# Decoder layer: windowed attention, linear recurrence, routed experts, final norm

A Trainium2 kernel in raw Bass, and a series of changes to it. Each change is traced through the code, then its result is given.

The kernel takes 1032 tokens, 1024 of a prompt and 8 of decoding, as nine tiles of up to 128 rows through attention and a recurrence, an output projection, a router that picks two of 32 experts, the experts and a final norm. Each engine has its own instruction stream with loops over tiles, feature blocks or expert units, and many buffers have two slots, indexed by `p`. Semaphores order the streams: a producing instruction adds to one with `then_inc`, and the consumer waits for a count built from its loop index. On VectorE the class `Order` counts increments of `dq`, so that `step` means one increment followed by a wait for all counted so far. GpSimd scatters the row numbers of routed tokens into `rowlist`, gathers expert inputs from `xtab` and spreads expert outputs into `ypair` by indirect DMA.

## The inputs

The reference program's inputs, by name, type and shape:

~~~text
x_prompt: float32 [1, 1024, 1024]
x_sample: float32 [8, 1, 1024]
cache_k_win: float32 [1, 8, 128, 2, 64]
cache_v_win: float32 [1, 8, 128, 2, 64]
state_conv: float32 [1, 8, 3, 512]
state_lru_h: float32 [1, 8, 512]
ln1_g: float32 [1, 1024]
w_in: float32 [1, 1024, 1792]
w_conv: float32 [1, 4, 512]
b_conv: float32 [1, 512]
w_rg_a: float32 [1, 8, 64, 64]
b_rg_a: float32 [1, 512]
w_rg_x: float32 [1, 8, 64, 64]
b_rg_x: float32 [1, 512]
lru_lambda: float32 [1, 512]
attn_sinks: float32 [1, 8]
gn_attn: float32 [1, 512]
gn_lru: float32 [1, 512]
w_out: float32 [1, 1024, 1024]
ln2_g: float32 [1, 1024]
w_router_grp: float32 [1, 1024, 4]
b_router_grp: float32 [1, 4]
w_router_exp: float32 [1, 1024, 32]
b_router_exp: float32 [1, 32]
w_exp_gate: float32 [1, 4, 8, 1024, 256]
w_exp_up: float32 [1, 4, 8, 1024, 256]
w_exp_down: float32 [1, 4, 8, 256, 1024]
final_g: float32 [1024]
~~~

## The kernel

This version passes the check below. Parts that the changes do not touch are left out, as marked.

~~~python
from contextlib import ExitStack
import numpy as np
import concourse.bass as bass
from concourse import mybir
F32 = mybir.dt.float32
BF16 = mybir.dt.bfloat16
I32 = mybir.dt.int32
U32 = mybir.dt.uint32
ALU = mybir.AluOpType
ACT = mybir.ActivationFunctionType
AX_X = mybir.AxisListType.X
ds = bass.ds
P = 128
D_MODEL = 1024
KD = D_MODEL // P
SEQ = 1024
NDEC = 8
TOKENS = SEQ + NDEC
NPT = SEQ // P
NT = NPT + 1
HEAD_DIM = 64
N_HEADS = 8
N_KV = 2
WINDOW = 128
ATTN = N_HEADS * HEAD_DIM
KV = N_KV * HEAD_DIM
QKV = ATTN + 2 * KV
LRU = D_MODEL - ATTN
NFT = LRU // P
CONV = 4
CHUNK = TOKENS // 3
PAST_LEN = 2048
N_GROUPS = 4
N_PER_GROUP = 8
NE = N_GROUPS * N_PER_GROUP
NR = N_GROUPS + NE
D_EXPERT = D_MODEL // 4
KF = D_EXPERT // P
TOPK = 2
CAP = P
MAXC = -(-TOKENS // CAP)
MAXV = TOPK * TOKENS // CAP
EPS = 1e-6
MASKED = -1e30
NOROW = 1 << 20
GELU_C = 0.7978845608028654
GELU_A = 0.044715
C_W, C_B, C_BA, C_BX, C_LAM, C_GN, C_ST, C_H0 = 0, 4, 5, 6, 7, 8, 9, 33
C_N = 41
O_XS, O_HS, O_XL, O_HL, O_N = 0, 8, 16, 19, 20
K_ID, K_UP, K_MASK, K_CS, K_THR, K_IE, K_IV, K_VALID = 0, 128, 256, 1280, 1856, 1864, 1896, 1912
K_N = 1912 + NT
class Order:
    def __init__(self, eng, sem):
        self.eng, self.sem, self.base, self.n = eng, sem, 0, 0
    def did(self, instruction):
        instruction.then_inc(self.sem, 1)
        self.n += 1
    def wait(self):
        self.eng.wait_ge(self.sem, self.base + self.n)
    def step(self, instruction):
        self.did(instruction)
        self.wait()
    def at(self, base):
        self.base, self.n = base, 0
def build(nc, a):
    xtab = nc.dram_tensor("xtab", (NT * P, D_MODEL), F32).ap()
    ypair = nc.dram_tensor("ypair", (TOPK * TOKENS, D_MODEL), F32).ap()
    rowlist = nc.dram_tensor("rowlist", (CAP * NE * MAXC, 2), I32).ap()
    vnew = nc.dram_tensor("vnew", (NDEC, KV), F32).ap()
    with ExitStack() as ctx:
        def sb(name, shape, dt=F32):
            return ctx.enter_context(nc.sbuf_tensor(name, shape, dt))
        def sem(name):
            return ctx.enter_context(nc.semaphore(name))
        class Region:
            def __init__(self, name, words):
                self.t, self.words, self.at = sb(name, [P, words]), words, 0
            def cut(self, *shape):
                n = int(np.prod(shape))
                v = self.t[:, self.at:self.at + n]
                self.at += n
                assert self.at <= self.words, (self.at, self.words)
                if len(shape) == 2:
                    v = v.rearrange("p (a b) -> p a b", a=shape[0])
                if len(shape) == 3:
                    v = v.rearrange("p (a b c) -> p a b c", a=shape[0], b=shape[1])
                return v
            def phase(self, at=0):
                self.at = at
        PS = ctx.enter_context(nc.psum_tensor("PS", [P, 8, 512], F32))
# ... lines 92 to 113 left out
        RA = Region("RA", KD * NT * P)
# ... lines 115 to 117 left out
        RB = Region("RB", KD * NT * P)
        mT_all = RB.cut(KD, NT * P)
        RB.phase(NFT * NT * P)
        PT = RB.cut(4, 512)
        t1 = RB.cut(ATTN + KV)
        t2 = RB.cut(ATTN + KV)
        WXP = KD * D_EXPERT * 2 + KF * D_MODEL
        RC = Region("RC", KD * D_MODEL)
# ... lines 126 to 131 left out
        RE = Region("RE", 9900)
# ... lines 133 to 146 left out
        RD = Region("RD", 9240)
        E = RD.cut(4, 512)
# ... lines 149 to 195 left out
        M = RD.cut(NE)
# ... lines 197 to 215 left out
        gfb = RD.cut(D_MODEL)
        junk = sb("junk", [P, D_MODEL], BF16)
        idxg = sb("idxg", [P, 8], U32)
        idxp = sb("idxp", [P, 8], U32)
        idxs = sb("idxs", [P, 2, 2], U32)
        pays = sb("pays", [P, 2, 4], I32)
        lists = sb("lists", [P, NE * MAXC, 2], I32)
        pidg = sb("pidg", [P, 2, 1], I32)
        pids = sb("pids", [P, 2, 1], I32)
        vtab = sb("vtab", [1, 2 * MAXV + 2], I32)
        names = """cst_in par_in wqkv_in mem0 x_sq x_var x_rstd xT_ps xs_ok xTall_ok s_ps nmax_ok exp_ok es_ok
        qkv_ps u_ok v_ok pt_ps pta_ok ptd_ok o_ps rot_ok qkT_ps qz_ok kT_ok attn_ok aT_ps aT_ok
        ssa_ok drv_ok expl_ok diag_ok rbc_ps rbc_ok xl_ps yg_ps gt_ps xl_ok conv_ok y_ok gate_ok s_ok y2_ok inn_ok th_ok
        sqrt_ok lru_ok sqb_ok sqacc_ok cp_ok pre_in vnew_out vnew_in sa_q sa_s sa_e sa_sx sa_n sa_pt sa_pte sa_pv sa_m sa_sq
        ss_ps ssl_ok varal_ok ral_ok smo_out kwin_out vwin_out kv_dec wout_in op_ps x2_ok ss2_ok var2_ok rs2_ok xn_ok
        xT2_ps xT2a_ok xT2d_ok r_ps lgx_ok ege_ok top_ok eexp_ok M_ok rk_ps idx_ok pay_ok lists_init lists_in mts_ok
        cnt_ok vtab_ok passed xgT_ps xga_ok xgd_ok gu_ps th2_ok h_ok hT_ps hTa_ok y_ps yoa_ok yod_ok pidg_ok pids_ok
        x3_ok ss3_ok var3_ok rs3_ok ob_ok gm0 dq aq pq g_free x3a gf_in""".split()
        S = {n: sem(n) for n in names}
        x_in = [sem("x_in0"), sem("x_in1")]
        x_in2 = [sem("x_in2_0"), sem("x_in2_1")]
        wxy_in = [sem("wxy_in0"), sem("wxy_in1")]
        xt_out = [sem("xt_out0"), sem("xt_out1")]
        scat = [sem("scat0"), sem("scat1")]
        wexp_in = [sem("wexp_in0"), sem("wexp_in1")]
        xg_in = [sem("xg_in0"), sem("xg_in1")]
        yo_out = [sem("yo_out0"), sem("yo_out1")]
        yp_in = [sem("yp_in0"), sem("yp_in1")]
        o_out = [sem("o_out0"), sem("o_out1")]
        block = ctx.enter_context(nc.Block())
        def w(eng, name, value):
            eng.wait_ge(S[name], value)
        def alone(eng):
            eng.sem_inc(S["passed"], 1)
        @block.sync
        def _(sp):
            def load_x(t, p, rows, sems):
                sp.dma_start(xin[0:rows, p, :], a["x"][ds(t * P, rows), :]).then_inc(sems[p], 16)
            sp.dma_start(cst[:, :], a["cst"]).then_inc(S["cst_in"], 16)
            load_x(0, 0, P, x_in)
# ... lines 256 to 258 left out
            sp.dma_start(sinkb[:, :], a["sinks"].partition_broadcast(P)).then_inc(S["par_in"], 16)
            sp.dma_start(brb[:, :], a["b_router"].partition_broadcast(P)).then_inc(S["par_in"], 16)
            sp.dma_start(wqkv, a["wqkv"]).then_inc(S["wqkv_in"], 16)
            load_x(1, 1, P, x_in)
            sp.dma_start(a["s_k"][:, 0:WINDOW - 1, :], a["cache_k"][:, 1:WINDOW, :]).then_inc(S["kv_dec"], 16)
            sp.dma_start(a["s_v"][:, 0:WINDOW - 1, :], a["cache_v"][:, 1:WINDOW, :]).then_inc(S["kv_dec"], 16)
            sp.dma_start(a["s_c"], a["conv_old"][:, 1:CONV - 1, :]).then_inc(S["kv_dec"], 16)
            def reload_x(t, p, rows):
                w(sp, "xT_ps", 2 * t - 2)
                alone(sp)
                w(sp, "x_sq", t - 1)
                load_x(t, p, rows, x_in)
            with sp.Fori(0, 3) as j:
                reload_x(2 * j + 2, 0, P)
                reload_x(2 * j + 3, 1, P)
            reload_x(8, 0, NDEC)
            def load_wxy(f, p):
                sp.dma_start(wxy[p], a["wxy"][f]).then_inc(wxy_in[p], 16)
                sp.dma_start(wgate[:, p, :], a["wgate"][f]).then_inc(wxy_in[p], 16)
# ... lines 278 to 281 left out
            sp.dma_start(a["p_k"], rot[:, 1, ATTN:]).then_inc(S["kwin_out"], 16)
            sp.dma_start(a["p_v"], v_all[:, NPT, :]).then_inc(S["kwin_out"], 16)
            sp.dma_start(a["s_k"][:, WINDOW - 1, :], rot[0:NDEC, 0, ATTN:]).then_inc(S["kwin_out"], 16)
            sp.dma_start(a["s_v"][:, WINDOW - 1, :], v_all[0:NDEC, NT, :]).then_inc(S["kwin_out"], 16)
            sp.dma_start(vnew, v_all[0:NDEC, NT, :]).then_inc(S["vnew_out"], 16)
            w(sp, "vnew_out", 16)
# ... lines 288 to 298 left out
            w(sp, "lru_ok", NFT)
            sp.dma_start(a["rec"], smo[:, :, :]).then_inc(S["smo_out"], 16)
            w(sp, "aT_ps", NPT)
            w(sp, "ss_ps", 1)
# ... lines 303 to 309 left out
            def step3(t, p, rows):
                w(sp, "xn_ok", t + 1)
                sp.dma_start(xtab[ds(t * P, P), :], xn[:, p, :]).then_inc(xt_out[p], 16)
                if rows:
                    w(sp, "x2_ok", 2 * t + 2)
                    load_x(t + 2, p, rows, x_in2)
# ... lines 316 to 337 left out
            def load_y(t, p, rows):
                sp.dma_start(yp[0:rows, p, :], ypair[ds(2 * t * P, 2 * rows), :].rearrange("(q two) d -> q (two d)", two=2))\
                  .then_inc(yp_in[p], 16)
# ... lines 341 to 343 left out
            def store_y(t, p, rows):
                w(sp, "ob_ok", t + 1)
                sp.dma_start(a["y"][ds(t * P, rows), :], ob[0:rows, p, :]).then_inc(o_out[p], 16)
            def step5(t, p, rows):
                w(sp, "x3_ok", t + 1)
                load_y(t + 2, p, rows)
                store_y(t, p, P)
# ... lines 351 to 353 left out
            step5(6, 0, NDEC)
            store_y(7, 1, P)
            store_y(8, 0, NDEC)
            sp.wait_ge(o_out[0], 16 * 5)
            sp.wait_ge(o_out[1], 16 * 4)
            w(sp, "kwin_out", 64)
            w(sp, "kv_dec", 48)
            w(sp, "smo_out", 16)
            w(sp, "vnew_in", 16)
        @block.gpsimd
        def _(pool):
            pool.memset(mhalf[:, :], -0.5).then_inc(S["mem0"], 1)
            pool.memset(ones[:, :], 1.0).then_inc(S["mem0"], 1)
            pool.memset(stat[:, :, :], 1.0).then_inc(S["mem0"], 1)
            pool.memset(qz, 0.0).then_inc(S["mem0"], 1)
            pool.memset(kT_all[:, 0:P], 0.0).then_inc(S["mem0"], 1)
            pool.memset(v_all[:, 0, :], 0.0).then_inc(S["mem0"], 1)
            pool.memset(mT_all[:, 0:NFT, SEQ:], 0.0).then_inc(S["mem0"], 1)
            pool.memset(lists[:, :, :], NOROW).then_inc(S["gm0"], 1)
            pool.wait_ge(S["gm0"], 1)
            pool.dma_start(rowlist.rearrange("(p n) c -> p n c", p=CAP), lists[:, :, :]).then_inc(S["lists_init"], 16)
            def root(out, var, sem):
                nc.gpsimd.tensor_tensor(out, var, mhalf[:, 0:1], ALU.pow).then_inc(S[sem], 1)
            w(pool, "mem0", 7)
            def tile1(t, p):
                w(pool, "xs_ok", 2 * t + 2)
                nc.gpsimd.tensor_copy(xT_all[:, :, ds(t * P, P)], xs[:, p]).then_inc(S["xTall_ok"], 1)
                w(pool, "x_var", t + 1)
                root(rsx[:, ds(t, 1)], varx[:, ds(t, 1)], "x_rstd")
            tile1(0, 0)
            with pool.Fori(0, 4) as j:
                tile1(2 * j + 1, 1)
                tile1(2 * j + 2, 0)
            w(pool, "aT_ps", NPT)
            w(pool, "qkT_ps", 2 * NT)
            w(pool, "attn_ok", NPT)
            w(pool, "ssa_ok", NPT)
            w(pool, "rbc_ps", 1)
            pool.memset(sqacc, 0.0).then_inc(S["pq"], 1)
            with pool.Fori(0, NFT) as f:
                w(pool, "y2_ok", f + 1)
                alone(pool)
                nc.gpsimd.tensor_scalar(inn, inn, GELU_A, 1.0, ALU.mult, ALU.add).then_inc(S["pq"], 1)
                w(pool, "pq", 2 * f + 2)
                nc.gpsimd.tensor_tensor(inn, inn, yb, ALU.mult).then_inc(S["inn_ok"], 1)
                w(pool, "sqb_ok", f + 1)
                nc.gpsimd.tensor_tensor(sqacc, sqacc, sqb, ALU.add).then_inc(S["pq"], 1)
                w(pool, "pq", 2 * f + 3)
            pool.memset(junk[:, 0:2], 0.0).then_inc(S["sqacc_ok"], 1)
            w(pool, "varal_ok", 1)
            nc.gpsimd.tensor_tensor(ral, val, mhalf[:, 0:1].to_broadcast([P, NT]), ALU.pow).then_inc(S["ral_ok"], 1)
            nc.gpsimd.tensor_tensor(val2[:, 1, :], val2[:, 0, :], mhalf[:, 0:1].to_broadcast([P, NT]), ALU.pow)\
              .then_inc(S["ral_ok"], 1)
            def stage(t, p):
                if not isinstance(t, int) or t >= 2:
                    w(pool, "op_ps", 2 * t - 2)
                nc.gpsimd.tensor_copy(mTs[:, p], mT_all[:, :, ds(t * P, P)]).then_inc(S["mts_ok"], 1)
            def root2(t):
                w(pool, "var2_ok", t + 1)
                root(rs2[:, ds(t, 1)], var2[:, ds(t, 1)], "rs2_ok")
            def scatter(t, p, rows):
                w(pool, "idx_ok", t + 1)
                nc.gpsimd.tensor_copy(pays[:, p, :], payload[:, ds(t, 1), :].rearrange("q o c -> q (o c)"))\
                  .then_inc(S["pay_ok"], 1)
                w(pool, "pay_ok", t + 1)
                alone(pool)
                for k in range(TOPK):
                    pool.indirect_dma_start(rowlist, bass.IndirectOffsetOnAxis(idxs[0:rows, p, k:k + 1], 0),
                                            pays[0:rows, p, 2 * k:2 * k + 2], None).then_inc(scat[p], 16)
            def scatter_done(p, rounds):
                pool.wait_ge(scat[p], 32 * rounds)
            w(pool, "ss_ps", 1)
# ... lines 426 to 448 left out
            scatter_done(0, 5)
            pool.dma_start(lists[:, :, :], rowlist.rearrange("(p n) c -> p n c", p=CAP)).then_inc(S["lists_in"], 16)
            for p in range(2):
                pool.wait_ge(xt_out[p], 16 * (5 - p))
            w(pool, "idx_ok", NT)
            w(pool, "cnt_ok", 1)
            pool.memset(xg, 0.0).then_inc(S["gm0"], 1)
            pool.wait_ge(S["gm0"], 2)
            w(pool, "lists_in", 16)
            def gather(n, col, p):
                if not (isinstance(n, int) and n < 2):
                    w(pool, "xgT_ps", 2 * n - 2)
                nc.gpsimd.tensor_copy(pidg[:, p, :], lists[:, ds(col, 1), 0]).then_inc(S["pidg_ok"], 1)
                w(pool, "pidg_ok", n + 1)
                alone(pool)
                pool.indirect_dma_start(xg[:, p, :], None, xtab,
                                        bass.IndirectOffsetOnAxis(pidg[:, p, :].bitcast(U32), 0),
                                        bounds_check=TOKENS - 1, oob_is_err=False).then_inc(xg_in[p], 16)
            def spread(n, col, p, rounds):
                if not (isinstance(rounds, int) and rounds == 0):
                    pool.wait_ge(yo_out[p], 16 * rounds)
                nc.gpsimd.tensor_copy(pids[:, p, :], lists[:, ds(col, 1), 1]).then_inc(S["pids_ok"], 1)
                w(pool, "pids_ok", n + 1)
                w(pool, "yoa_ok", n + 1)
                w(pool, "yod_ok", n + 1)
                alone(pool)
                pool.indirect_dma_start(ypair, bass.IndirectOffsetOnAxis(pids[:, p, :].bitcast(U32), 0),
                                        yo[:, p, :], None,
                                        bounds_check=TOPK * TOKENS - 1, oob_is_err=False).then_inc(yo_out[p], 16)
            gather(0, 0, 0)
            gather(1, MAXC, 1)
            with pool.Fori(0, NE // 2 - 1) as j:
                for p in range(2):
                    gather(2 * j + p + 2, (2 * j + p + 2) * MAXC, p)
                    spread(2 * j + p, (2 * j + p) * MAXC, p, j)
            for p in range(2):
                spread(NE - 2 + p, (NE - 2 + p) * MAXC, p, NE // 2 - 1)
            for p in range(2):
                pool.wait_ge(yo_out[p], 16 * (NE // 2))
            w(pool, "vtab_ok", 1)
            nv = pool.value_load(vtab[0:1, 2 * MAXV:2 * MAXV + 1], min_val=0, max_val=MAXV)
            with pool.If(nv > 0):
                with pool.Fori(0, nv) as v:
                    col = pool.value_load(vtab[0:1, ds(v + MAXV, 1)], min_val=0, max_val=NE * MAXC - 1)
                    w(pool, "xgT_ps", 2 * v + 2 * NE)
                    gather(v + NE, col, 0)
                    spread(v + NE, col, 0, v + NE // 2)
                    pool.wait_ge(yo_out[0], 16 * v + 16 * (NE // 2 + 1))
                w(pool, "vtab_ok", 1)
            pool.memset(junk[:, 0:2], 0.0).then_inc(S["g_free"], 1)
            with pool.Fori(0, NT) as t:
                w(pool, "var3_ok", t + 1)
                root(rs3[:, ds(t, 1)], ss3[:, ds(t, 1)], "rs3_ok")
        @block.scalar
        def _(act):
            A = nc.scalar.activation
# ... lines 505 to 507 left out
            def step1(t, p, rounds, att):
# ... lines 509 to 534 left out
                A(u_sb[:, 0:ATTN], PS[:, 4, :], ACT.Copy, scale=rsx[:, ds(t, 1)])
                A(u_sb[:, ATTN:], PS[:, 5, 0:KV], ACT.Copy, scale=rsx[:, ds(t, 1)]).then_inc(S["u_ok"], 1)
                A(v_all[:, ds(t + 1, 1), :], PS[:, 5, KV:2 * KV].rearrange("q (o c) -> q o c", o=1), ACT.Copy,
                  scale=rsx[:, ds(t, 1)]).then_inc(S["v_ok"], 1)
# ... lines 539 to 562 left out
            with act.Fori(0, NFT) as f:
# ... lines 564 to 574 left out
                w(act, "pq", 2 * f + 1)
                A(inn, yb, ACT.Square).then_inc(S["y2_ok"], 1)
                w(act, "inn_ok", f + 1)
                A(inn, inn, ACT.Tanh, scale=GELU_C).then_inc(S["th_ok"], 1)
                w(act, "s_ok", f + 1)
                A(sqh, trs, ACT.Sqrt).then_inc(S["sqrt_ok"], 1)
                w(act, "lru_ok", f + 1)
                A(sqb, yb, ACT.Square).then_inc(S["sqb_ok"], 1)
            w(act, "sa_s", 1 + 8 + 1)
            A(saS[0:8, :], saS[0:8, :], ACT.Exp)
# ... lines 585 to 587 left out
            def step3(t, p, rounds):
                w(act, "x2_ok", 2 * t + 2)
                w(act, "ss2_ok", t)
                A(junk[:, :], x2_all[:, ds(t, 1), :].rearrange("q o c -> q (o c)"), ACT.Square,
                  accum_out=ss2[:, ds(t, 1)]).then_inc(S["ss2_ok"], 1)
                w(act, "xT2_ps", 2 * t + 1)
                A(xT2[:, 0:4, :], PS[:, 4, :].rearrange("q (a c) -> q a c", a=4), ACT.Copy).then_inc(S["xT2a_ok"], 1)
                w(act, "lgx_ok", t + 1)
                A(eg, lg[:, 0:4], ACT.Exp, bias=sc[:, 0:1], accum_out=sc[:, 1:2]).then_inc(S["ege_ok"], 1)
                w(act, "top_ok", t + 1)
                A(sc[:, 3:4], toe[:, 1:2], ACT.Exp, bias=sc[:, 2:3]).then_inc(S["eexp_ok"], 1)
            with act.Fori(0, NT) as t:
                step3(t, 0, 0)
            def unit_x(n, p):
                w(act, "xgT_ps", 2 * n + 1)
                A(xgT[:, p, 0:4, :], PS[:, 0, :].rearrange("q (a c) -> q a c", a=4), ACT.Copy).then_inc(S["xga_ok"], 1)
            def unit_h(n, p):
                w(act, "gu_ps", n + 1)
                A(hh[:, p, :], PS[:, 2 + p, 0:D_EXPERT], ACT.Tanh, scale=0.5).then_inc(S["th2_ok"], 1)
                w(act, "hT_ps", n + 1)
                A(hT[:, p, :, :], PS[:, 4, 0:2 * P].rearrange("q (a c) -> q a c", a=2), ACT.Copy).then_inc(S["hTa_ok"], 1)
            def unit_y(n, p, rounds):
                if not (isinstance(rounds, int) and rounds == 0):
                    act.wait_ge(yo_out[p], 16 * rounds)
                w(act, "y_ps", 2 * n + 1)
                A(yo[:, p, 0:512], PS[:, 5, :], ACT.Copy).then_inc(S["yoa_ok"], 1)
            w(act, "cnt_ok", 1)
            unit_x(0, 0)
# ... lines 616 to 641 left out
        def _(dve):
            V = nc.vector
            dq = Order(dve, S["dq"])
            def bc(ap, n):
                return ap.rearrange("q (m o) -> q m o", o=1).to_broadcast([P, ap.shape[-1], n])
# ... lines 647 to 651 left out
            dq.step(V.tensor_scalar(z_, lam, -1.0, None, ALU.mult))
            V.tensor_tensor(e_, z_, lam, ALU.max).then_inc(S["expl_ok"], 1)
            w(dve, "drv_ok", 1)
            dq.step(V.tensor_scalar(z_, e_, 2.0, None, ALU.add))
# ... lines 656 to 667 left out
            def step1(t, p, att, mask):
# ... lines 669 to 672 left out
                if att:
                    for q in range(4):
# ... lines 675 to 678 left out
                        dq.did(V.reduce_max(mx[:, 2 * q:2 * q + 2], E[:, q, :].rearrange("q (a c) -> q a c", a=2), AX_X))
                    dq.wait()
                    dq.step(V.tensor_tensor(mx, mx, sinkb[:, :], ALU.max))
                    V.tensor_tensor(dsink, sinkb[:, :], mx, ALU.subtract)
# ... lines 683 to 801 left out
            dq.step(V.reduce_max(sa_mx[0:8, :], s3, AX_X))
            V.tensor_scalar(sa_mx[0:8, :], sa_mx[0:8, :], sinkc[:, :], None, ALU.max).then_inc(S["sa_s"], 1)
            w(dve, "sa_s", 9)
            def bc8(ap):
                return ap.rearrange("q (m o) -> q m o", o=1).to_broadcast([8, NDEC, P])
# ... lines 807 to 815 left out
            for lo in range(2):
                half = slice(64 * lo, 64 * lo + 64)
                dq.did(V.tensor_copy(saT[half], PS[half, 3, 0:64].rearrange("q (b t two) -> q t b two", two=2, b=NDEC)[:, :, :, lo]))
            dq.wait()
            for lo in range(2):
                half = slice(64 * lo, 64 * lo + 64)
                V.tensor_tensor(mT_all[half, 0:NFT, SEQ:TOKENS], saT[half],
                                gna[half, :].rearrange("q (m o) -> q m o", o=1).to_broadcast([64, NFT, NDEC]), ALU.mult)\
                    .then_inc(S["sa_m"], 1)
            w(dve, "ss_ps", 1)
            dq.did(V.tensor_copy(ssl[:, 0:NPT], PS[:, 4, 0:NPT]))
            dq.did(V.tensor_copy(ssl[0:8, NPT:NT], PS[0:8, 4, NPT:NT]))
            dq.step(V.tensor_copy(ssa[0:8, NPT:NT], PS[0:8, 4, 16:17]))
            V.tensor_scalar(val, ssa, 1.0 / ATTN, EPS, ALU.mult, ALU.add)
            V.tensor_scalar(val2[:, 0, :], ssl, 1.0 / LRU, EPS, ALU.mult, ALU.add).then_inc(S["varal_ok"], 1)
            dq.step(V.memset(cnt, 0.0))
            dq.step(V.memset(lg, -3e38))
            w(dve, "ral_ok", 2)
            w(dve, "pre_in", 16)
            def x2_half(t, p, n, rounds):
                if n == 0:
                    dve.wait_ge(x_in2[p], 16 * rounds)
                cols = slice(512 * n, 512 * n + 512)
                w(dve, "op_ps", 2 * t + n + 1)
                w(dve, "x2_ok", 2 * t + n)
                dq.step(V.scalar_tensor_tensor(x2t, PS[:, 2 * n, :], ral[:, ds(t, 1)], xin[:, p, cols], ALU.mult, ALU.add))
                V.scalar_tensor_tensor(x2_all[:, ds(t, 1), cols].rearrange("q o c -> q (o c)"), PS[:, 2 * n + 1, :],
                                       val2[:, 1, ds(t, 1)], x2t, ALU.mult, ALU.add).then_inc(S["x2_ok"], 1)
            def norm2(t, p, rounds):
                w(dve, "ss2_ok", t + 1)
                V.tensor_scalar(var2[:, ds(t, 1)], ss2[:, ds(t, 1)], 1.0 / D_MODEL, EPS, ALU.mult, ALU.add)\
                    .then_inc(S["var2_ok"], 1)
                w(dve, "rs2_ok", t + 1)
                if not (isinstance(rounds, int) and rounds == 0):
                    dve.wait_ge(xt_out[p], 16 * rounds)
                V.scalar_tensor_tensor(xn[:, p, :], x2_all[:, ds(t, 1), :].rearrange("q o c -> q (o c)"), rs2[:, ds(t, 1)],
                                       g2b, ALU.mult, ALU.mult).then_inc(S["xn_ok"], 1)
            def route(t):
                w(dve, "xT2_ps", 2 * t + 2)
                V.tensor_copy(xT2[:, 4:8, :], PS[:, 5, :].rearrange("q (a c) -> q a c", a=4)).then_inc(S["xT2d_ok"], 1)
                w(dve, "r_ps", t + 1)
                w(dve, "idx_ok", t)
                dq.did(V.tensor_tensor(lg[:, 0:4], PS[:, 6, 0:4], brb[:, 0:4], ALU.add))
                dq.did(V.tensor_tensor(le, PS[:, 6, 4:NR], brb[:, 4:NR], ALU.add))
                dq.wait()
                alone(dve)
                dq.did(V.max(top, lg))
                dq.wait()
                alone(dve)
                dq.did(V.max_index(idxg[:, :], top, lg))
                V.tensor_scalar(sc[:, 0:1], top[:, 0:1], -1.0, None, ALU.mult).then_inc(S["lgx_ok"], 1)
                dq.wait()
                dq.step(V.tensor_copy(sc[:, 4:5], idxg[:, 0:1]))
                dq.step(V.tensor_scalar(ohg, cst[:, K_IE:K_IE + 4], sc[:, 4:5], None, ALU.is_equal))
                dq.step(V.tensor_tensor(lem, le.rearrange("q (g e) -> q e g", g=N_GROUPS),
                                        ohg.rearrange("q (o g) -> q o g", o=1).to_broadcast([P, N_PER_GROUP, N_GROUPS]), ALU.mult))
                dq.did(V.reduce_sum(les, lem, AX_X))
                dq.wait()
                alone(dve)
                dq.did(V.max(toe, les))
                dq.wait()
                alone(dve)
                dq.did(V.max_index(idxp[:, :], toe, les))
                V.tensor_scalar(sc[:, 2:3], toe[:, 0:1], -1.0, None, ALU.mult).then_inc(S["top_ok"], 1)
                dq.wait()
                dq.step(V.tensor_copy(rr[:, 0, :], idxp[:, 0:2]))
                dq.step(V.tensor_scalar(sc[:, 4:5], sc[:, 4:5], float(N_PER_GROUP), None, ALU.mult))
                dq.step(V.tensor_scalar(rr[:, 0, :], rr[:, 0, :], sc[:, 4:5], None, ALU.add))
                for k in range(TOPK):
                    dq.did(V.tensor_scalar(oh[:, k, :], cst[:, K_IE:K_IE + NE], rr[:, 0, k:k + 1], None, ALU.is_equal))
                dq.wait()
                dq.step(V.tensor_tensor(M, oh[:, 0, :], oh[:, 1, :], ALU.add))
                V.tensor_scalar(M, M, cst[:, ds(t + K_VALID, 1)], None, ALU.mult).then_inc(S["M_ok"], 1)
# ... lines 889 to 907 left out
            def place(t, p, rounds):
                if not (isinstance(rounds, int) and rounds == 0):
                    dve.wait_ge(scat[p], 32 * rounds)
                V.scalar_tensor_tensor(idxs[:, p, :], rr[:, 1, :], float(NE * MAXC), rr[:, 3, :], ALU.mult, ALU.add)\
                    .then_inc(S["idx_ok"], 1)
# ... lines 913 to 916 left out
            def step3(t, p, rounds):
                x2_half(t, p, 1, None)
                norm2(t, p, rounds[0])
                if rounds[1] is not None:
                    x2_half(t + 1, 1 - p, 0, rounds[1])
                route(t)
                place(t, p, rounds[0])
# ... lines 924 to 941 left out
            dq.did(V.reduce_sum(ev[:, 0, :], lev, AX_X))
            dq.wait()
            dq.step(V.reduce_sum(ev[:, 1, :], lex, AX_X))
            dq.step(V.tensor_tensor(ev[:, 1, :], cst[:, K_IV:K_IV + MAXV], ev[:, 1, :], ALU.subtract))
            dq.step(V.scalar_tensor_tensor(ev[:, 1, :], ev[:, 0, :], float(MAXC), ev[:, 1, :], ALU.mult, ALU.add))
            dq.step(V.tensor_scalar(ev[:, 1, :], ev[:, 1, :], 1.0, None, ALU.add))
            V.tensor_copy(vtab[:, 0:2 * MAXV], ev[0:1].rearrange("q a c -> q (a c)"))
            V.tensor_copy(vtab[:, 2 * MAXV:2 * MAXV + 1], incl[0:1, NE - 1:NE]).then_inc(S["vtab_ok"], 1)
            w(dve, "vtab_ok", 1)
            for p in range(2):
                dve.wait_ge(xt_out[p], 16 * (5 - p))
            w(dve, "op_ps", 2 * NT)
            V.memset(thrq, 0.0).then_inc(S["cnt_ok"], 1)
            def unit_x(n, p):
                w(dve, "xgT_ps", 2 * n + 2)
                V.tensor_copy(xgT[:, p, 4:8, :], PS[:, 1, :].rearrange("q (a c) -> q a c", a=4)).then_inc(S["xgd_ok"], 1)
            def unit_h(n, p):
                w(dve, "th2_ok", n + 1)
                dq.step(V.scalar_tensor_tensor(hh[:, p, :], hh[:, p, :], 1.0, PS[:, 2 + p, 0:D_EXPERT], ALU.add, ALU.mult))
                V.scalar_tensor_tensor(hh[:, p, :], hh[:, p, :], 0.5, PS[:, 2 + p, D_EXPERT:2 * D_EXPERT], ALU.mult, ALU.mult)\
                    .then_inc(S["h_ok"], 1)
            def unit_y(n, p, rounds):
                if not (isinstance(rounds, int) and rounds == 0):
                    dve.wait_ge(yo_out[p], 16 * rounds)
                w(dve, "y_ps", 2 * n + 2)
                V.tensor_copy(yo[:, p, 512:1024], PS[:, 6, :]).then_inc(S["yod_ok"], 1)
            base4 = dq.base + dq.n
            dq.at(base4)
# ... lines 970 to 992 left out
            def add_y(t, p, rounds, base):
                dve.wait_ge(yp_in[p], 16 * rounds)
                x2 = x2_all[:, ds(t, 1), :].rearrange("q o c -> q (o c)")
                V.scalar_tensor_tensor(x2, yp[:, p, 0:D_MODEL], comb[:, ds(t, 1), 0:1].rearrange("q o c -> q (o c)"), x2,
                                       ALU.mult, ALU.add).then_inc(S["x3a"], 1)
                w(dve, "x3a", t + 1)
                V.scalar_tensor_tensor(x2, yp[:, p, D_MODEL:], comb[:, ds(t, 1), 1:2].rearrange("q o c -> q (o c)"), x2,
                                       ALU.mult, ALU.add).then_inc(S["x3_ok"], 1)
            def finish(t, p, rounds):
                w(dve, "ss3_ok", t + 1)
                V.tensor_scalar(ss3[:, ds(t, 1)], ss3[:, ds(t, 1)], 1.0 / D_MODEL, EPS, ALU.mult, ALU.add)\
                    .then_inc(S["var3_ok"], 1)
                w(dve, "rs3_ok", t + 1)
                if not (isinstance(rounds, int) and rounds == 0):
                    dve.wait_ge(o_out[p], 16 * rounds)
                V.scalar_tensor_tensor(ob[:, p, :], x2_all[:, ds(t, 1), :].rearrange("q o c -> q (o c)"), rs3[:, ds(t, 1)],
                                       gfb, ALU.mult, ALU.mult).then_inc(S["ob_ok"], 1)
# ... lines 1010 to 1022 left out
        def _(pe):
            MM, TR = nc.tensor.matmul, nc.tensor.transpose
# ... lines 1025 to 1141 left out
            def op_half(t, p, n):
                if n == 0:
                    w(pe, "mts_ok", t + 1)
                if not isinstance(t, int) or t > 0:
                    w(pe, "x2_ok", 2 * t - 1 + n)
                for g in range(2):
                    for k in range(4):
                        o = MM(PS[:, 2 * n + g, :], mTs[:, p, 4 * g + k, :], wout[:, 4 * g + k, 512 * n:512 * n + 512],
                               start=(k == 0), stop=(k == 3))
                o.then_inc(S["op_ps"], 1)
            def xT2_(t, p):
                w(pe, "xn_ok", t + 1)
                for k in range(KD):
                    o = TR(PS[:, 4 + k // 4, (k % 4) * P:(k % 4 + 1) * P], xn[:, p, k * P:(k + 1) * P], ident)
                    if k % 4 == 3:
                        o.then_inc(S["xT2_ps"], 1)
            def router(t):
                w(pe, "xT2a_ok", t + 1)
                w(pe, "xT2d_ok", t + 1)
                for k in range(KD):
                    o = MM(PS[:, 6, 0:NR], xT2[:, k, :], wr[:, k, :], start=(k == 0), stop=(k == KD - 1))
                o.then_inc(S["r_ps"], 1)
            def ranks(t):
                w(pe, "M_ok", t + 1)
                MM(PS[:, 7, 0:NE], upper, M, start=True, stop=True)
                MM(PS[:, 7, NE:2 * NE], ones[:, :], M, start=True, stop=True).then_inc(S["rk_ps"], 1)
            def step3(t, p):
                op_half(t + 1, 1 - p, 0)
                xT2_(t, p)
                router(t)
                op_half(t + 1, 1 - p, 1)
                ranks(t)
# ... lines 1174 to 1182 left out
            def unit_x(n, p, rounds):
                pe.wait_ge(xg_in[p], 16 * rounds)
                if not (isinstance(n, int) and n == 0):
                    w(pe, "xga_ok", n)
                    w(pe, "xgd_ok", n)
                for k in range(KD):
                    o = TR(PS[:, k // 4, (k % 4) * P:(k % 4 + 1) * P], xg[:, p, k * P:(k + 1) * P], ident)
                    if k % 4 == 3:
                        o.then_inc(S["xgT_ps"], 1)
            def unit_gu(n, p, rounds):
                w(pe, "xga_ok", n + 1)
                w(pe, "xgd_ok", n + 1)
                pe.wait_ge(wexp_in[p], 16 * rounds)
                for k in range(KD):
                    o = MM(PS[:, 2 + p, :], xgT[:, p, k, :], wexp[p][:, k * 512:(k + 1) * 512], start=(k == 0), stop=(k == KD - 1))
                o.then_inc(S["gu_ps"], 1)
            def unit_hT(n, p):
                w(pe, "h_ok", n + 1)
                for k in range(KF):
                    o = TR(PS[:, 4, k * P:(k + 1) * P], hh[:, p, k * P:(k + 1) * P], ident)
                o.then_inc(S["hT_ps"], 1)
            def unit_y(n, p):
                w(pe, "hTa_ok", n + 1)
                if not (isinstance(n, int) and n == 0):
                    w(pe, "yoa_ok", n)
                    w(pe, "yod_ok", n)
                for half in range(2):
                    for k in range(KF):
                        o = MM(PS[:, 5 + half, :], hT[:, p, k, :],
                               wexp[p][:, KD * 512 + k * D_MODEL + half * 512:KD * 512 + k * D_MODEL + half * 512 + 512],
                               start=(k == 0), stop=(k == KF - 1))
                    o.then_inc(S["y_ps"], 1)
            unit_x(0, 0, 1)
            unit_gu(0, 0, 1)
# ... lines 1217 to 1233 left out
            with pe.If(nv > 0):
                with pe.Fori(0, nv) as v:
# ... lines 1236 to 1238 left out
                    unit_y(v + NE, 0)
                w(pe, "vtab_ok", 1)
def constants():
    c = np.zeros((P, K_N), np.float32)
    c[:, K_ID:K_ID + P] = np.eye(P)
    c[:, K_UP:K_UP + P] = np.triu(np.ones((P, P)), 1)
    r, k = np.arange(P)[:, None], np.arange(2 * P)[None, :]
    seen = (k > r) & (k <= r + P)
    for kind, ok in enumerate((seen & (k >= P), seen)):
        m = np.where(ok, 0.0, MASKED)
        c[:, K_MASK + 512 * kind:K_MASK + 512 * (kind + 1)] = np.concatenate([m, m], 1)
    inv = 10000.0 ** (-2.0 * np.arange(32) / HEAD_DIM)
    for t in range(NT):
        pos = t * P + np.arange(P) if t < NPT else np.full(P, PAST_LEN)
        ang = pos.astype(np.float32)[:, None] * inv.astype(np.float32)[None, :]
        c[:, K_CS + 64 * t:K_CS + 64 * t + 32] = np.cos(ang)
        c[:, K_CS + 64 * t + 32:K_CS + 64 * t + 64] = np.sin(ang)
    c[:, K_THR:K_THR + 8] = CAP * np.arange(1, 9)
    c[:, K_IE:K_IE + NE] = np.arange(NE)
    c[:, K_IV:K_IV + MAXV] = np.arange(MAXV)
    c[:, K_VALID:K_VALID + NT] = 1.0
    c[NDEC:, K_VALID + NPT] = 0.0
    tok = (np.arange(NT)[None, :] * P + np.arange(P)[:, None]).astype(np.int32)
    pay = np.stack([tok, 2 * tok, tok, 2 * tok + 1], -1).astype(np.int32)
    return c, pay
def layout(inputs):
    n = {k: np.asarray(v) for k, v in inputs.items()}
    pair = [0, 4, 1, 5, 2, 6, 3, 7]
    cst, pay = constants()
# ... lines 1268 to 1270 left out
    def tiles(m):
        return np.ascontiguousarray(m.reshape(-1, P, m.shape[1]).transpose(1, 0, 2))
# ... lines 1273 to 1279 left out
    def chan(v):
        return v.reshape(NFT, P, -1).transpose(1, 0, 2)
# ... lines 1282 to 1285 left out
    wo = n["w_out"][0]
    woa = wo[:ATTN].reshape(N_HEADS, HEAD_DIM, D_MODEL)[pair].reshape(ATTN, D_MODEL)
    wgu = np.concatenate([n["w_exp_gate"][0], n["w_exp_up"][0]], -1).reshape(NE, KD, P, 2 * D_EXPERT)
    wd = n["w_exp_down"][0].reshape(NE, KF, P, D_MODEL)
    wexp = np.concatenate([wgu.transpose(0, 2, 1, 3).reshape(NE, P, -1), wd.transpose(0, 2, 1, 3).reshape(NE, P, -1)], 2)
    ck, cv = n["cache_k_win"][0], n["cache_v_win"][0]
    out = {
        "x": np.concatenate([n["x_prompt"][0], n["x_sample"][:, 0]], 0),
        "cst": cst, "payload": pay, "g1": n["ln1_g"][0].reshape(KD, P).T, "gna": gna,
        "sinkc": n["attn_sinks"][0][pair][:, None], "sinks": n["attn_sinks"][0][pair], "chp": chp,
        "wr": tiles(np.concatenate([n["w_router_grp"][0], n["w_router_exp"][0]], 1)),
        "kTs": ck.reshape(NDEC, WINDOW, KV).transpose(2, 0, 1), "Vs": cv.reshape(NDEC, WINDOW, KV).transpose(1, 0, 2),
        "b_router": np.concatenate([n["b_router_grp"][0], n["b_router_exp"][0]]),
        "g2": n["ln2_g"][0], "gf": n["final_g"], "wqkv": tiles(wqkv), "wxy": wxy, "wgate": wg,
        "wout": tiles(np.concatenate([woa, wo[ATTN:]], 0)), "wexp": wexp,
        "conv_old": n["state_conv"][0], "cache_k": ck.reshape(NDEC, WINDOW, KV), "cache_v": cv.reshape(NDEC, WINDOW, KV),
    }
    return {k: np.ascontiguousarray(v) for k, v in out.items()}
OUTS = {"y": (TOKENS, D_MODEL), "p_k": (WINDOW, KV), "p_v": (WINDOW, KV), "s_k": (NDEC, WINDOW, KV),
        "s_v": (NDEC, WINDOW, KV), "s_c": (NDEC, CONV - 2, LRU), "rec": (P, NFT, O_N)}
def program(arrays):
    import concourse.bacc as bacc
    nc = bacc.Bacc("TRN2", target_bir_lowering=False, num_devices=1)
    aps = {k: nc.dram_tensor("in_" + k, v.shape, mybir.dt.from_np(v.dtype), kind="ExternalInput").ap() for k, v in arrays.items()}
    aps.update({k: nc.dram_tensor("out_" + k, s, F32, kind="ExternalOutput").ap() for k, s in OUTS.items()})
    build(nc, aps)
    return nc
def kernel(**inputs):
    from concourse.bass_utils import run_bass_kernel_spmd as run
    arrays = layout(inputs)
    nc = program(arrays)
    r = run(nc, [{"in_" + k: v for k, v in arrays.items()}], core_ids=[0]).results[0]
    y, rec = r["out_y"], r["out_rec"]
    def rows(lo, hi):
        return rec[:, :, lo:hi].transpose(2, 1, 0).reshape(hi - lo, LRU)
    xs, hs, xlast, hlast = rows(O_XS, O_HS), rows(O_HS, O_XL), rows(O_XL, O_HL), rows(O_HL, O_N)
    s_conv = np.concatenate([r["out_s_c"], xs[:, None]], 1)[None]
    win = (1, 1, WINDOW, N_KV, HEAD_DIM)
    swin = (1, NDEC, WINDOW, N_KV, HEAD_DIM)
    return (y[:SEQ].reshape(1, SEQ, D_MODEL), y[SEQ:].reshape(NDEC, 1, D_MODEL), r["out_p_k"].reshape(win),
            r["out_p_v"].reshape(win), xlast.reshape(1, 1, 3, LRU), hlast.reshape(1, 1, LRU),
            r["out_s_k"].reshape(swin), r["out_s_v"].reshape(swin), s_conv, hs.reshape(1, NDEC, LRU))
~~~

## The check

Each version is built for the chip and then run in the instruction-level simulator with its race detector on. The run must end, and the outputs must be finite and agree with the reference within bounds. A version can fail by a data race (a PSUM bank conflict among them), a semaphore race, a deadlock, NaN or inf, wrong values, a read of memory that it has not written, or a refusal by the build. The simulator fills memory that was never written with NaN and refuses most reads of bytes that still belong to an earlier tile.

## Change 1, to the kernel above

This one passes the check and is taken as given; a later change starts from it.

~~~diff
--- before.py
+++ after.py
@@ -471,7 +471,6 @@
                 w(pool, "pids_ok", n + 1)
                 w(pool, "yoa_ok", n + 1)
                 w(pool, "yod_ok", n + 1)
-                alone(pool)
                 pool.indirect_dma_start(ypair, bass.IndirectOffsetOnAxis(pids[:, p, :].bitcast(U32), 0),
                                         yo[:, p, :], None,
                                         bounds_check=TOPK * TOKENS - 1, oob_is_err=False).then_inc(yo_out[p], 16)
@@ -856,12 +855,8 @@
                 w(dve, "r_ps", t + 1)
                 w(dve, "idx_ok", t)
                 dq.did(V.tensor_tensor(lg[:, 0:4], PS[:, 6, 0:4], brb[:, 0:4], ALU.add))
-                dq.did(V.tensor_tensor(le, PS[:, 6, 4:NR], brb[:, 4:NR], ALU.add))
-                dq.wait()
-                alone(dve)
-                dq.did(V.max(top, lg))
-                dq.wait()
-                alone(dve)
+                dq.step(V.tensor_tensor(le, PS[:, 6, 4:NR], brb[:, 4:NR], ALU.add))
+                dq.step(V.max(top, lg))
                 dq.did(V.max_index(idxg[:, :], top, lg))
                 V.tensor_scalar(sc[:, 0:1], top[:, 0:1], -1.0, None, ALU.mult).then_inc(S["lgx_ok"], 1)
                 dq.wait()
~~~

## Change 2, to the kernel above

~~~diff
--- before.py
+++ after.py
@@ -374,7 +374,7 @@
             pool.dma_start(rowlist.rearrange("(p n) c -> p n c", p=CAP), lists[:, :, :]).then_inc(S["lists_init"], 16)
             def root(out, var, sem):
                 nc.gpsimd.tensor_tensor(out, var, mhalf[:, 0:1], ALU.pow).then_inc(S[sem], 1)
-            w(pool, "mem0", 7)
+            w(pool, "mem0", 6)
             def tile1(t, p):
                 w(pool, "xs_ok", 2 * t + 2)
                 nc.gpsimd.tensor_copy(xT_all[:, :, ds(t * P, P)], xs[:, p]).then_inc(S["xTall_ok"], 1)
@@ -384,6 +384,11 @@
             with pool.Fori(0, 4) as j:
                 tile1(2 * j + 1, 1)
                 tile1(2 * j + 2, 0)
+            def poly(f):
+                w(pool, "y2_ok", f + 1)
+                nc.gpsimd.tensor_scalar(inn, inn, GELU_A, 1.0, ALU.mult, ALU.add).then_inc(S["pq"], 1)
+                w(pool, "pq", 1 + 2 * f)
+                nc.gpsimd.tensor_tensor(inn, inn, yb, ALU.mult).then_inc(S["inn_ok"], 1)
             w(pool, "aT_ps", NPT)
             w(pool, "qkT_ps", 2 * NT)
             w(pool, "attn_ok", NPT)
@@ -392,7 +397,6 @@
             pool.memset(sqacc, 0.0).then_inc(S["pq"], 1)
             with pool.Fori(0, NFT) as f:
                 w(pool, "y2_ok", f + 1)
-                alone(pool)
                 nc.gpsimd.tensor_scalar(inn, inn, GELU_A, 1.0, ALU.mult, ALU.add).then_inc(S["pq"], 1)
                 w(pool, "pq", 2 * f + 2)
                 nc.gpsimd.tensor_tensor(inn, inn, yb, ALU.mult).then_inc(S["inn_ok"], 1)
@@ -416,7 +420,6 @@
                 nc.gpsimd.tensor_copy(pays[:, p, :], payload[:, ds(t, 1), :].rearrange("q o c -> q (o c)"))\
                   .then_inc(S["pay_ok"], 1)
                 w(pool, "pay_ok", t + 1)
-                alone(pool)
                 for k in range(TOPK):
                     pool.indirect_dma_start(rowlist, bass.IndirectOffsetOnAxis(idxs[0:rows, p, k:k + 1], 0),
                                             pays[0:rows, p, 2 * k:2 * k + 2], None).then_inc(scat[p], 16)
~~~

The change lowers the GpSimd wait on `mem0` from 7 to 6, adds a function `poly`, and removes `alone` from the GELU loop and from `scatter`. Two things are to be checked: whether six increments of `mem0` cover every memset that later GpSimd work depends on, and whether both indirect DMAs in `scatter` are issued only after `pay_ok` shows `pays` written.

Seven GpSimd memsets add 1 each to `mem0`: `mhalf`, `ones`, `stat`, `qz`, `kT_all`, `v_all` and, seventh, `mT_all[:, 0:NFT, SEQ:]`. An eighth memset, of `lists`, is the first to add to `gm0`, and `pool.wait_ge(S["gm0"], 1)` stands ahead of the `mem0` wait. The Trainium skill (GPSIMD Engine Reference) states that an instruction completes when all eight cores are done with it, and that each core starts the next instruction once it has finished its share of the one before. A finished eighth memset therefore means seven finished ones. `root` reads `mhalf` and `stage` reads `mT_all` behind that point, so 6 in place of 7 releases nothing early.

In `scatter` the copy into `pays[:, p, :]` adds 1 to `pay_ok`, and `w(pool, "pay_ok", t + 1)` needs the copy of call t. Both DMAs of `for k in range(TOPK)` follow this wait in the queue and so read written payloads. `alone` only incremented `passed`. The diff defines `poly` without calling it, so the definition emits no instruction.

Verdict: it passes the check.

Result: the version passed the check.

## Change 3, on top of change 1

~~~diff
--- before.py
+++ after.py
@@ -229,7 +229,7 @@
         sqrt_ok lru_ok sqb_ok sqacc_ok cp_ok pre_in vnew_out vnew_in sa_q sa_s sa_e sa_sx sa_n sa_pt sa_pte sa_pv sa_m sa_sq
         ss_ps ssl_ok varal_ok ral_ok smo_out kwin_out vwin_out kv_dec wout_in op_ps x2_ok ss2_ok var2_ok rs2_ok xn_ok
         xT2_ps xT2a_ok xT2d_ok r_ps lgx_ok ege_ok top_ok eexp_ok M_ok rk_ps idx_ok pay_ok lists_init lists_in mts_ok
-        cnt_ok vtab_ok passed xgT_ps xga_ok xgd_ok gu_ps th2_ok h_ok hT_ps hTa_ok y_ps yoa_ok yod_ok pidg_ok pids_ok
+        cnt_ok vtab_ok xgT_ps xga_ok xgd_ok gu_ps th2_ok h_ok hT_ps hTa_ok y_ps yoa_ok yod_ok pidg_ok pids_ok
         x3_ok ss3_ok var3_ok rs3_ok ob_ok gm0 dq aq pq g_free x3a gf_in""".split()
         S = {n: sem(n) for n in names}
         x_in = [sem("x_in0"), sem("x_in1")]
@@ -245,8 +245,6 @@
         block = ctx.enter_context(nc.Block())
         def w(eng, name, value):
             eng.wait_ge(S[name], value)
-        def alone(eng):
-            eng.sem_inc(S["passed"], 1)
         @block.sync
         def _(sp):
             def load_x(t, p, rows, sems):
@@ -262,10 +260,8 @@
             load_x(1, 1, P, x_in)
             sp.dma_start(a["s_k"][:, 0:WINDOW - 1, :], a["cache_k"][:, 1:WINDOW, :]).then_inc(S["kv_dec"], 16)
             sp.dma_start(a["s_v"][:, 0:WINDOW - 1, :], a["cache_v"][:, 1:WINDOW, :]).then_inc(S["kv_dec"], 16)
-            sp.dma_start(a["s_c"], a["conv_old"][:, 1:CONV - 1, :]).then_inc(S["kv_dec"], 16)
             def reload_x(t, p, rows):
                 w(sp, "xT_ps", 2 * t - 2)
-                alone(sp)
                 w(sp, "x_sq", t - 1)
                 load_x(t, p, rows, x_in)
             with sp.Fori(0, 3) as j:
@@ -357,7 +353,7 @@
             sp.wait_ge(o_out[0], 16 * 5)
             sp.wait_ge(o_out[1], 16 * 4)
             w(sp, "kwin_out", 64)
-            w(sp, "kv_dec", 48)
+            w(sp, "kv_dec", 32)
             w(sp, "smo_out", 16)
             w(sp, "vnew_in", 16)
         @block.gpsimd
@@ -384,6 +380,11 @@
             with pool.Fori(0, 4) as j:
                 tile1(2 * j + 1, 1)
                 tile1(2 * j + 2, 0)
+            def poly(f):
+                w(pool, "y2_ok", f + 1)
+                nc.gpsimd.tensor_scalar(inn, inn, GELU_A, 1.0, ALU.mult, ALU.add).then_inc(S["pq"], 1)
+                w(pool, "pq", 1 + 2 * f)
+                nc.gpsimd.tensor_tensor(inn, inn, yb, ALU.mult).then_inc(S["inn_ok"], 1)
             w(pool, "aT_ps", NPT)
             w(pool, "qkT_ps", 2 * NT)
             w(pool, "attn_ok", NPT)
@@ -392,7 +393,6 @@
             pool.memset(sqacc, 0.0).then_inc(S["pq"], 1)
             with pool.Fori(0, NFT) as f:
                 w(pool, "y2_ok", f + 1)
-                alone(pool)
                 nc.gpsimd.tensor_scalar(inn, inn, GELU_A, 1.0, ALU.mult, ALU.add).then_inc(S["pq"], 1)
                 w(pool, "pq", 2 * f + 2)
                 nc.gpsimd.tensor_tensor(inn, inn, yb, ALU.mult).then_inc(S["inn_ok"], 1)
@@ -416,7 +416,6 @@
                 nc.gpsimd.tensor_copy(pays[:, p, :], payload[:, ds(t, 1), :].rearrange("q o c -> q (o c)"))\
                   .then_inc(S["pay_ok"], 1)
                 w(pool, "pay_ok", t + 1)
-                alone(pool)
                 for k in range(TOPK):
                     pool.indirect_dma_start(rowlist, bass.IndirectOffsetOnAxis(idxs[0:rows, p, k:k + 1], 0),
                                             pays[0:rows, p, 2 * k:2 * k + 2], None).then_inc(scat[p], 16)
@@ -460,7 +459,6 @@
                     w(pool, "xgT_ps", 2 * n - 2)
                 nc.gpsimd.tensor_copy(pidg[:, p, :], lists[:, ds(col, 1), 0]).then_inc(S["pidg_ok"], 1)
                 w(pool, "pidg_ok", n + 1)
-                alone(pool)
                 pool.indirect_dma_start(xg[:, p, :], None, xtab,
                                         bass.IndirectOffsetOnAxis(pidg[:, p, :].bitcast(U32), 0),
                                         bounds_check=TOKENS - 1, oob_is_err=False).then_inc(xg_in[p], 16)
@@ -864,12 +862,8 @@
                 dq.step(V.tensor_scalar(ohg, cst[:, K_IE:K_IE + 4], sc[:, 4:5], None, ALU.is_equal))
                 dq.step(V.tensor_tensor(lem, le.rearrange("q (g e) -> q e g", g=N_GROUPS),
                                         ohg.rearrange("q (o g) -> q o g", o=1).to_broadcast([P, N_PER_GROUP, N_GROUPS]), ALU.mult))
-                dq.did(V.reduce_sum(les, lem, AX_X))
-                dq.wait()
-                alone(dve)
-                dq.did(V.max(toe, les))
-                dq.wait()
-                alone(dve)
+                dq.step(V.reduce_sum(les, lem, AX_X))
+                dq.step(V.max(toe, les))
                 dq.did(V.max_index(idxp[:, :], toe, les))
                 V.tensor_scalar(sc[:, 2:3], toe[:, 0:1], -1.0, None, ALU.mult).then_inc(S["top_ok"], 1)
                 dq.wait()
@@ -1297,7 +1291,7 @@
     }
     return {k: np.ascontiguousarray(v) for k, v in out.items()}
 OUTS = {"y": (TOKENS, D_MODEL), "p_k": (WINDOW, KV), "p_v": (WINDOW, KV), "s_k": (NDEC, WINDOW, KV),
-        "s_v": (NDEC, WINDOW, KV), "s_c": (NDEC, CONV - 2, LRU), "rec": (P, NFT, O_N)}
+        "s_v": (NDEC, WINDOW, KV), "rec": (P, NFT, O_N)}
 def program(arrays):
     import concourse.bacc as bacc
     nc = bacc.Bacc("TRN2", target_bir_lowering=False, num_devices=1)
@@ -1314,7 +1308,7 @@
     def rows(lo, hi):
         return rec[:, :, lo:hi].transpose(2, 1, 0).reshape(hi - lo, LRU)
     xs, hs, xlast, hlast = rows(O_XS, O_HS), rows(O_HS, O_XL), rows(O_XL, O_HL), rows(O_HL, O_N)
-    s_conv = np.concatenate([r["out_s_c"], xs[:, None]], 1)[None]
+    s_conv = np.concatenate([np.asarray(inputs["state_conv"])[:, :, 1:], xs[None, :, None]], 2)
     win = (1, 1, WINDOW, N_KV, HEAD_DIM)
     swin = (1, NDEC, WINDOW, N_KV, HEAD_DIM)
     return (y[:SEQ].reshape(1, SEQ, D_MODEL), y[SEQ:].reshape(NDEC, 1, D_MODEL), r["out_p_k"].reshape(win),
~~~

The change removes `alone`, its remaining calls and `passed`, assembles `s_conv` on the host instead of copying `s_c` by DMA, and adds a function `poly`. Two things are to be checked: whether each instruction that followed an `alone` call is still held by the waits before it, and whether the host concatenation and `kv_dec` at 32 match the outputs and DMAs that remain.

In `reload_x` the load follows `w(sp, "xT_ps", 2 * t - 2)` and `w(sp, "x_sq", t - 1)`; `alone` sat between them, and both waits remain. The GELU `tensor_scalar` keeps `y2_ok` at f + 1, the DMAs of `scatter` keep `pay_ok` at t + 1, and the DMA of `gather` keeps `pidg_ok` at n + 1. In `route`, `dq.step` on `reduce_sum` and on `V.max(toe, les)` is `did` followed by `wait`, so `base + n` is awaited after each. `alone` only incremented `passed`, so every instruction keeps its holds. `poly` is defined without a call in the diff and emits nothing.

The `s_k` and `s_v` copies add 16 each to `kv_dec`, so 32 is the full count. The removed DMA copied rows 1 and 2 of `state_conv[0]` into (8, 2, 512). The host now slices `[:, :, 1:]`, (1, 8, 2, 512), and joins `xs[None, :, None]`, (1, 8, 1, 512), on axis 2. The result is the (1, 8, 3, 512) of the former concatenation, and `s_c` leaves `OUTS` too.

Verdict: it passes the check.

Result: the version passed the check.

## Change 4, on top of change 3

~~~diff
--- before.py
+++ after.py
@@ -220,8 +220,7 @@
         idxs = sb("idxs", [P, 2, 2], U32)
         pays = sb("pays", [P, 2, 4], I32)
         lists = sb("lists", [P, NE * MAXC, 2], I32)
-        pidg = sb("pidg", [P, 2, 1], I32)
-        pids = sb("pids", [P, 2, 1], I32)
+        pid = sb("pid", [P, 2, 2], I32)
         vtab = sb("vtab", [1, 2 * MAXV + 2], I32)
         names = """cst_in par_in wqkv_in mem0 x_sq x_var x_rstd xT_ps xs_ok xTall_ok s_ps nmax_ok exp_ok es_ok
         qkv_ps u_ok v_ok pt_ps pta_ok ptd_ok o_ps rot_ok qkT_ps qz_ok kT_ok attn_ok aT_ps aT_ok
@@ -229,7 +228,7 @@
         sqrt_ok lru_ok sqb_ok sqacc_ok cp_ok pre_in vnew_out vnew_in sa_q sa_s sa_e sa_sx sa_n sa_pt sa_pte sa_pv sa_m sa_sq
         ss_ps ssl_ok varal_ok ral_ok smo_out kwin_out vwin_out kv_dec wout_in op_ps x2_ok ss2_ok var2_ok rs2_ok xn_ok
         xT2_ps xT2a_ok xT2d_ok r_ps lgx_ok ege_ok top_ok eexp_ok M_ok rk_ps idx_ok pay_ok lists_init lists_in mts_ok
-        cnt_ok vtab_ok xgT_ps xga_ok xgd_ok gu_ps th2_ok h_ok hT_ps hTa_ok y_ps yoa_ok yod_ok pidg_ok pids_ok
+        cnt_ok vtab_ok xgT_ps xga_ok xgd_ok gu_ps th2_ok h_ok hT_ps hTa_ok y_ps yoa_ok yod_ok pid_ok
         x3_ok ss3_ok var3_ok rs3_ok ob_ok gm0 dq aq pq g_free x3a gf_in""".split()
         S = {n: sem(n) for n in names}
         x_in = [sem("x_in0"), sem("x_in1")]
@@ -455,41 +454,35 @@
             pool.wait_ge(S["gm0"], 2)
             w(pool, "lists_in", 16)
             def gather(n, col, p):
-                if not (isinstance(n, int) and n < 2):
-                    w(pool, "xgT_ps", 2 * n - 2)
-                nc.gpsimd.tensor_copy(pidg[:, p, :], lists[:, ds(col, 1), 0]).then_inc(S["pidg_ok"], 1)
-                w(pool, "pidg_ok", n + 1)
+                nc.gpsimd.tensor_copy(pid[:, p, :], lists[:, ds(col, 1), :].rearrange("q o c -> q (o c)"))\
+                  .then_inc(S["pid_ok"], 1)
+                w(pool, "pid_ok", n + 1)
                 pool.indirect_dma_start(xg[:, p, :], None, xtab,
-                                        bass.IndirectOffsetOnAxis(pidg[:, p, :].bitcast(U32), 0),
+                                        bass.IndirectOffsetOnAxis(pid[:, p, 0:1].bitcast(U32), 0),
                                         bounds_check=TOKENS - 1, oob_is_err=False).then_inc(xg_in[p], 16)
-            def spread(n, col, p, rounds):
-                if not (isinstance(rounds, int) and rounds == 0):
-                    pool.wait_ge(yo_out[p], 16 * rounds)
-                nc.gpsimd.tensor_copy(pids[:, p, :], lists[:, ds(col, 1), 1]).then_inc(S["pids_ok"], 1)
-                w(pool, "pids_ok", n + 1)
+            def spread(n, p):
                 w(pool, "yoa_ok", n + 1)
                 w(pool, "yod_ok", n + 1)
-                pool.indirect_dma_start(ypair, bass.IndirectOffsetOnAxis(pids[:, p, :].bitcast(U32), 0),
+                pool.indirect_dma_start(ypair, bass.IndirectOffsetOnAxis(pid[:, p, 1:2].bitcast(U32), 0),
                                         yo[:, p, :], None,
                                         bounds_check=TOPK * TOKENS - 1, oob_is_err=False).then_inc(yo_out[p], 16)
             gather(0, 0, 0)
             gather(1, MAXC, 1)
             with pool.Fori(0, NE // 2 - 1) as j:
                 for p in range(2):
+                    spread(2 * j + p, p)
+                    pool.wait_ge(yo_out[p], 16 * (j + 1))
                     gather(2 * j + p + 2, (2 * j + p + 2) * MAXC, p)
-                    spread(2 * j + p, (2 * j + p) * MAXC, p, j)
             for p in range(2):
-                spread(NE - 2 + p, (NE - 2 + p) * MAXC, p, NE // 2 - 1)
-            for p in range(2):
+                spread(NE - 2 + p, p)
                 pool.wait_ge(yo_out[p], 16 * (NE // 2))
             w(pool, "vtab_ok", 1)
             nv = pool.value_load(vtab[0:1, 2 * MAXV:2 * MAXV + 1], min_val=0, max_val=MAXV)
             with pool.If(nv > 0):
                 with pool.Fori(0, nv) as v:
                     col = pool.value_load(vtab[0:1, ds(v + MAXV, 1)], min_val=0, max_val=NE * MAXC - 1)
-                    w(pool, "xgT_ps", 2 * v + 2 * NE)
                     gather(v + NE, col, 0)
-                    spread(v + NE, col, 0, v + NE // 2)
+                    spread(v + NE, 0)
                     pool.wait_ge(yo_out[0], 16 * v + 16 * (NE // 2 + 1))
                 w(pool, "vtab_ok", 1)
             pool.memset(junk[:, 0:2], 0.0).then_inc(S["g_free"], 1)
@@ -820,8 +813,7 @@
                                 gna[half, :].rearrange("q (m o) -> q m o", o=1).to_broadcast([64, NFT, NDEC]), ALU.mult)\
                     .then_inc(S["sa_m"], 1)
             w(dve, "ss_ps", 1)
-            dq.did(V.tensor_copy(ssl[:, 0:NPT], PS[:, 4, 0:NPT]))
-            dq.did(V.tensor_copy(ssl[0:8, NPT:NT], PS[0:8, 4, NPT:NT]))
+            dq.did(V.tensor_copy(ssl, PS[:, 4, 0:NT]))
             dq.step(V.tensor_copy(ssa[0:8, NPT:NT], PS[0:8, 4, 16:17]))
             V.tensor_scalar(val, ssa, 1.0 / ATTN, EPS, ALU.mult, ALU.add)
             V.tensor_scalar(val2[:, 0, :], ssl, 1.0 / LRU, EPS, ALU.mult, ALU.add).then_inc(S["varal_ok"], 1)
@@ -1236,7 +1228,7 @@
     for kind, ok in enumerate((seen & (k >= P), seen)):
         m = np.where(ok, 0.0, MASKED)
         c[:, K_MASK + 512 * kind:K_MASK + 512 * (kind + 1)] = np.concatenate([m, m], 1)
-    inv = 10000.0 ** (-2.0 * np.arange(32) / HEAD_DIM)
+    inv = np.float32(10000.0) ** (np.float32(-2.0) * np.arange(32, dtype=np.float32) / np.float32(HEAD_DIM))
     for t in range(NT):
         pos = t * P + np.arange(P) if t < NPT else np.full(P, PAST_LEN)
         ang = pos.astype(np.float32)[:, None] * inv.astype(np.float32)[None, :]
@@ -1287,7 +1279,7 @@
         "b_router": np.concatenate([n["b_router_grp"][0], n["b_router_exp"][0]]),
         "g2": n["ln2_g"][0], "gf": n["final_g"], "wqkv": tiles(wqkv), "wxy": wxy, "wgate": wg,
         "wout": tiles(np.concatenate([woa, wo[ATTN:]], 0)), "wexp": wexp,
-        "conv_old": n["state_conv"][0], "cache_k": ck.reshape(NDEC, WINDOW, KV), "cache_v": cv.reshape(NDEC, WINDOW, KV),
+        "cache_k": ck.reshape(NDEC, WINDOW, KV), "cache_v": cv.reshape(NDEC, WINDOW, KV),
     }
     return {k: np.ascontiguousarray(v) for k, v in out.items()}
 OUTS = {"y": (TOKENS, D_MODEL), "p_k": (WINDOW, KV), "p_v": (WINDOW, KV), "s_k": (NDEC, WINDOW, KV),
~~~

The change merges `pidg` and `pids` into `pid`, reorders `gather` and `spread` with different waits, copies `ssl` in one instruction, computes `inv` in float32 and drops `conv_old`. Two things are to be checked: whether `xg` and `pid` slots are free before each `gather` refills them, and whether every partition of `PS[:, 4, NPT]` holds a written value fit for `ssl` and the later `pow`.

`gather` refills slot p after `spread(2 * j + p, p)` and `pool.wait_ge(yo_out[p], 16 * (j + 1))`. That spread is number j + 1 on the slot, so its DMA is done with `pid[:, p, 1:2]`. It was issued behind `yoa_ok`, which follows `y_ps` and, on TensorE, the transposes of the same unit's `xg[:, p]`. The earlier gather has landed and been read, so both slots are free.

The last tile holds TOKENS − SEQ = 8 tokens, and the version it starts from took column `NPT` from `PS[0:8, 4, NPT:NT]`. `V.tensor_copy(ssl, PS[:, 4, 0:NT])` takes 128 partitions. Bank 4 served earlier work, such as the signed projection read by `A(u_sb[:, 0:ATTN], PS[:, 4, :]`. The old copy, cut to partitions 0 to 7, points to sums of squares for those 8 rows alone, so partitions 8 to 127 hold leftovers there.

`val2[:, 0, :]` becomes `ssl` / 512 + 1e-6, negative wherever the leftover is below −0.000512. GpSimd raises it to −0.5, which gives NaN for a negative base, in `val2[:, 1, :]`. `x2_half` at t = 8 reads that column on all 128 partitions.

Verdict: it produces NaN or inf.

Result: the version produced NaN or inf.

~~~text
NonfiniteError: val2 has 62 nan elements, 48.4375%
~~~

## Change 5, on top of change 2

~~~diff
--- before.py
+++ after.py
@@ -357,7 +357,7 @@
             sp.wait_ge(o_out[0], 16 * 5)
             sp.wait_ge(o_out[1], 16 * 4)
             w(sp, "kwin_out", 64)
-            w(sp, "kv_dec", 48)
+            w(sp, "kv_dec", 32)
             w(sp, "smo_out", 16)
             w(sp, "vnew_in", 16)
         @block.gpsimd
@@ -374,7 +374,7 @@
             pool.dma_start(rowlist.rearrange("(p n) c -> p n c", p=CAP), lists[:, :, :]).then_inc(S["lists_init"], 16)
             def root(out, var, sem):
                 nc.gpsimd.tensor_tensor(out, var, mhalf[:, 0:1], ALU.pow).then_inc(S[sem], 1)
-            w(pool, "mem0", 6)
+            w(pool, "mem0", 7)
             def tile1(t, p):
                 w(pool, "xs_ok", 2 * t + 2)
                 nc.gpsimd.tensor_copy(xT_all[:, :, ds(t * P, P)], xs[:, p]).then_inc(S["xTall_ok"], 1)
@@ -397,6 +397,7 @@
             pool.memset(sqacc, 0.0).then_inc(S["pq"], 1)
             with pool.Fori(0, NFT) as f:
                 w(pool, "y2_ok", f + 1)
+                alone(pool)
                 nc.gpsimd.tensor_scalar(inn, inn, GELU_A, 1.0, ALU.mult, ALU.add).then_inc(S["pq"], 1)
                 w(pool, "pq", 2 * f + 2)
                 nc.gpsimd.tensor_tensor(inn, inn, yb, ALU.mult).then_inc(S["inn_ok"], 1)
@@ -420,6 +421,7 @@
                 nc.gpsimd.tensor_copy(pays[:, p, :], payload[:, ds(t, 1), :].rearrange("q o c -> q (o c)"))\
                   .then_inc(S["pay_ok"], 1)
                 w(pool, "pay_ok", t + 1)
+                alone(pool)
                 for k in range(TOPK):
                     pool.indirect_dma_start(rowlist, bass.IndirectOffsetOnAxis(idxs[0:rows, p, k:k + 1], 0),
                                             pays[0:rows, p, 2 * k:2 * k + 2], None).then_inc(scat[p], 16)
~~~

The change lowers the final wait on `kv_dec` from 48 to 32, raises the GpSimd wait on `mem0` to 7, and puts `alone` back into the GELU loop and `scatter`. Two things are to be checked: whether the `s_k`, `s_v` and `s_c` copies are all complete when the kernel ends, and whether `mem0` reaches 7 with every memset that GpSimd relies on counted.

Three DMAs of the SP queue, into `a["s_k"]`, `a["s_v"]` and `a["s_c"]`, are issued back to back and add 16 each to `kv_dec`, 48 in all. The Trainium skill (DMA: Bandwidth & Descriptors) states that completion is not in order per issuing engine, and that transfers in flight on one semaphore fill each other's count. The sum 32 is therefore met by `s_k` with `s_v`, and equally by `s_v` with `s_c` or `s_k` with `s_c`. `w(sp, "kv_dec", 32)` does not tell which of the three has landed, and the waits after it name `smo_out` and `vnew_in`. Only 48 stands for all three.

For `mem0`, the memsets of `mhalf`, `ones`, `stat`, `qz`, `kT_all`, `v_all` and `mT_all` add 1 each, so 7 is reached and counts all of them. The restored `alone` calls increment `passed` and wait for nothing. This place holds.

The closing wait on `kv_dec` can thus be met by different pairs of the three increments, and which pair meets it depends on the order in which they land.

Verdict: it fails with a semaphore race.

Result: the version failed with a semaphore race.

~~~text
SemaphoreRace: SP (I-362) waits for semaphore $170 kv_dec >= 32, which can be met by SP (I-66) (incremented it to 16), SP (I-67) (incremented it to 32) and also by SP (I-67) (incremented it to 32), SP (I-68) (incremented it to 48): on hardware the wait may pass after either.
~~~
